# A change to a kernel

A Trainium2 kernel in raw Bass. Each change is traced through the code before it is run; then its result is given, and at the end why.

## The inputs

From the reference program:

~~~python
D_MODEL = 1024
BATCH = 1
SEQ = 512
DEPTH = 2
HEAD_DIM = 64
N_EVEN = (DEPTH + 1) // 2
N_ODD = DEPTH // 2
NORM_EPS = 1e-6
D_FF = ((8 * D_MODEL // 3 + 255) // 256) * 256
POOL_WINDOWS = (2, 4, 8, 16)
POOL_GROUPS = len(POOL_WINDOWS)
POOL_WIDTH = D_MODEL // 4
POOL_GC = POOL_WIDTH // POOL_GROUPS
ATTN_Q_HEADS = (3 * D_MODEL // 4) // HEAD_DIM
ATTN_KV_HEADS = ATTN_Q_HEADS // 3
GQA_GROUP = ATTN_Q_HEADS // ATTN_KV_HEADS
WINDOW = 128
ATTN_BLOCK = 128
ROPE_THETA = 10000.0
EVEN_IN = POOL_WIDTH + (ATTN_Q_HEADS + 2 * ATTN_KV_HEADS) * HEAD_DIM
EVEN_MIX = POOL_WIDTH + ATTN_Q_HEADS * HEAD_DIM
CONV_CH = D_MODEL // 2
CONV_K = 31
SSM_INNER = D_MODEL
SSM_HEAD_DIM = 64
SSM_HEADS = SSM_INNER // SSM_HEAD_DIM
SSM_GROUPS = 4
SSM_STATE = 128
SSM_CONV = 4
SSM_CHUNK = 128
SSM_XBC = SSM_INNER + 2 * SSM_GROUPS * SSM_STATE
ODD_IN = 2 * CONV_CH + SSM_INNER + SSM_XBC + 2 * SSM_HEADS
ODD_MIX = CONV_CH + SSM_INNER
GRID_W = 64
Q_BLOCK = 128
EPS = 1e-6
def setup_inputs(seed=0):
    out = dict(first_inputs(seed))
    for name, value in second_inputs(seed + 1).items():
        if name != "x":
            out[name + "_2"] = value
    return out
def setup_inputs(seed=0):
    import zlib
    import numpy as np
    out = dict(_drawn_inputs(seed))
    spreads = {}
    factors = {'ev_sink': 8.0,
     'cv_ln_b': 4.383,
     'ssm_conv_b': 2.782,
     'q_norm_g_2': 7.412,
     'k_norm_g_2': 7.501,
     'q_a_norm_g_2': 5.779}
    for name, (base, spread) in spreads.items():
        noise = np.random.default_rng([zlib.crc32(name.encode()), seed]).standard_normal(out[name].shape)
        drawn = base * np.exp(spread * noise) if base else spread * noise
        out[name] = jnp.asarray(drawn.astype(out[name].dtype))
    for name, factor in factors.items():
        out[name] = (out[name] * factor).astype(out[name].dtype)
    return out
~~~

## The kernel

This version passes the check below. Parts that the changes do not touch are left out, as marked.

~~~python
from collections import namedtuple
from contextlib import ExitStack
import concourse.bass as bass
import numpy as np
from concourse import mybir
P = 128
S = 512
D = 1024
KD = D // P
F = 2816
NF = F // P
EPS = 1e-6
# ... lines 13 to 25 left out
ACCS = 5
# ... lines 27 to 75 left out
        self.tiles = 0
# ... lines 77 to 87 left out
    def at(self, name):
        return self.marks.get(name, 0)
    def copy(self):
        k = Counts()
        k.blocks, k.tiles, k.hidden, k.sums, k.squares = self.blocks, self.tiles, self.hidden, self.sums, self.squares
# ... lines 93 to 114 left out
        return self.early_tile + j if j < self.skip else self.tile + j - self.skip
class Chain:
    def __init__(self, eng, sem):
        self.eng, self.sem, self.n = eng, sem, 0
    def step(self, ins):
        self.n += 1
        ins.then_inc(self.sem, 1)
        return self.n
    def link(self, ins):
        self.eng.wait_ge(self.sem, self.step(ins))
def build(nc, t, stop=99):
    with ExitStack() as ctx:
        def sb(name, shape, dt=F32):
            return ctx.enter_context(nc.sbuf_tensor(name, shape, dt))
        def sem(name):
            return ctx.enter_context(nc.semaphore(name))
        def over(under, *tensors):
            with ExitStack() as same:
                return [same.enter_context(nc.sbuf_tensor(name, shape, dt)) for name, shape, dt in tensors]
        x = sb("x", [P, KD, S])
        y, = over("xh", ("y", [P, KD, S], F32))
        o_e, = over("xh, xl", ("o_e", [P, WEIGHTS, 640], F32))
        x_hi, = over("xh, xl", ("x_hi", [P, 8, 1024], F32R))
        xh = sb("xh", [P, KD, S], F32R)
        xl = sb("xl", [P, KD, S], F32R)
        w_raw, = over("w_lo", ("w_raw", [P, RING, 1024], F32))
        w_lo = sb("w_lo", [P, RING, 1024], F32R)
        w_hi = sb("w_hi", [P, RING, 1024], F32R)
        ident = sb("ident", [P, P])
        meancol = sb("meancol", [P, 6])
        gains = sb("gains", [P, 20, KD])
        stat = sb("stat", [P, 2, 48])
        red = sb("red", [P, 4, 12])
        tok = sb("tok", [P, 4, 6])
        sb("fill", [P, 48])
        sqsum = sb("sqsum", [P, S])
        tmp = sb("tmp", [P, 2, S])
        g_lo, = over("work", ("g_lo", [P, CONV_T, S], F32R))
        seventh_lo = over("work", ("work_gap", [P, 6, S], F32), ("seventh_lo", [P, 1024], F32R))[1]
        work = sb("work", [P, KD, S])
        sq = work[:, 6:8, :]
        factor = sqsum[:]
        sig, h = work[:, 0:2, :], work[:, 2:6, :]
# ... lines 158 to 164 stand in the diff
            ("e_nsink", [P, 6, 2], F32), ("e_mask", [P, 2, P], BF16), ("e_ident", [P, P], BF16), ("e_fill", [P, 64], BF16),
            ("e_pw", [P, 2, S], F32), ("e_u", [P, 2, S + 16], F32),
            ("e_a", [P, 2, S + 16], F32), ("e_qk", [P, 8, S], F32), ("e_v", [P, 2, S], F32),
            ("m_hi", [P, KD, S], F32R), ("m_lo", [P, KD, S], F32R))
        odd_fixed = [("o_tab", [P, 2 + 2 * P], F32), ("o_small", [P, 234], F32), ("o_a", [32, 2], F32),
                     ("o_r", [32, S], F32), ("o_dt", [P, 4, 32], F32), ("o_nr", [P, 4, 32], F32),
                     ("o_mask", [P, 2, P], BF16), ("identb", [P, P], BF16), ("o_r3", [96, S], BF16), ("o_part", [32, S], BF16),
                     ("o_pick", [96, 32], BF16), ("o_fill", [96, 96], BF16), ("o_x", [P, KD, S], F32), ("o_b", [P, SG, S], F32),
                     ("o_c", [P, SG, S], F32)]
        o_tab, o_small, o_a, o_r, o_dt, o_nr, o_mask, identb, o_r3, o_part, o_pick, _, o_x, o_b, o_c, o_xt, o_z, o_g, o_cv = over(
            "hh", *odd_fixed, ("o_xt", [P, 4, D], F32), ("o_z", [P, KD, S], F32), ("o_g", [P, CONV_T, S], F32),
            ("o_cv", [P, CONV_T, S], F32))
        y_lo, _, z_hi, g_hi = over("hh", *[(n + "_", s, d) for n, s, d in odd_fixed[:-2]], ("y_lo", [P, 2, SG, S], F32R),
                                   ("gap1", [P, 4, D], F32), ("z_hi", [P, KD, S], F32R), ("g_hi", [P, CONV_T, S], F32R))[-4:]
        o_y = over("hh", *[(n + "__", s, d) for n, s, d in odd_fixed], ("gap1_", [P, 4, D], F32), ("o_y", [P, KD, S], F32))[-1]
        o_at, o_bt, o_ct, o_kt = (work[:, 6, q * P:(q + 1) * P] for q in range(4))
        o_ln = work[:, 7, 0:P]
        o_sum, o_product = sqsum[:], tmp[:]
        tab2 = [("b_tab", [P, 4 * S + 2 * P], F32), ("b_small", [P, 64], F32)]
        head2 = [("c_hi", [P, QR + KR, S], F32R), ("c_lo", [P, QR + KR, S], F32R)]
        mid2 = [("b_qk", [P, RAWS, S], F32), ("b_va", [P, S], F32), ("b_partner", [P, 2, S], F32)]
        b_tab, b_small, c_hi, c_lo, b_qk, b_va, b_partner, b_qn, b_qr, b_kn, b_kr, b_vb = over(
            "hh", *tab2, *head2, *mid2, ("b_qn", [P, 4, S], F32), ("b_qr", [P, 2, S], F32), ("b_kn", [P, 4, S], F32),
            ("b_kr", [P, S], F32), ("b_vb", [P, 4, S], F32))
        hi_a = over("hh", ("hi_a", [P, 4, S], F32R))[0]
        hi_b = over("hh", ("b_gap", [P, 4 * S + 2 * P + 64], F32), ("b_gap2", [P, 2 * (QR + KR) * S], F32),
                    ("b_gap3", [P, (RAWS + 3) * S], F32), ("b_gap4", [P, 15 * S], F32), ("hi_b", [P, 5, S], F32R))[-1]
        qk_lo, _, qn_lo, _, kn_lo = over("hh", *[(n + "_l", s, d) for n, s, d in tab2 + head2], ("qk_lo", [P, RAWS, S], F32R),
                                         ("qk_gap", [P, 3 * S], F32), ("qn_lo", [P, 4, S], F32R), ("qr_gap", [P, 2 * S], F32),
                                         ("kn_lo", [P, 4, S], F32R))[4:]
        (ya_hi, ya_lo, b_turned, yb_hi, yb_lo, mm_hi, mm_lo) = over(
            "hh", *[(n + "_", s, d) for n, s, d in tab2], ("ya_hi", [P, 4, S], F32R), ("ya_lo", [P, 4, S], F32R),
            ("b_turned", [P, 2, S], F32), ("yb_hi", [P, 4, S], F32R), ("yb_lo", [P, 4, S], F32R),
            ("mm_hi", [P, KD, S], F32R), ("mm_lo", [P, KD, S], F32R))[2:]
        c_raw = over("hh", *[(n + "__", s, d) for n, s, d in tab2 + head2 + mid2], ("c_raw", [P, QR + KR, S], F32))[-1]
        hidden = [("ph", [P, 8, S], F32R), ("pl", [P, 8, S], F32R), ("sh", [P, 4, 3 * HALF], F32R), ("sl", [P, 4, 3 * HALF], F32R)]
        ph, pl, sh, sl, extra_lo, y_tok = over("hh", *hidden, ("extra_lo", [P, 7, 1024], F32R), ("y_tok", [P, 4, D], F32))
        extra_raw = over("hh", *[(n + "_", s, d) for n, s, d in hidden], ("extra_raw", [P, 7, 1024], F32))[-1]
        hh = sb("hh", [P, NF, S], F32R)
        hl = sb("hl", [P, NF, S], F32R)
        with ExitStack() as same:
            scores = [same.enter_context(nc.psum_tensor(f"scores{i}", [P, 2, S], F32)) for i in range(2)]
# ... lines 207 to 209 left out
        bank = [ctx.enter_context(nc.psum_tensor(f"bank{i}", [P, S], F32)) for i in range(8)]
# ... lines 211 to 214 left out
        blocks_done, acc_drained = sem("blocks_done"), sem("acc_drained")
# ... lines 216 to 221 left out
        dve_step = sem("dve_step")
# ... lines 223 to 231 left out
        side_done, raw_copied, rotated = sem("side_done"), sem("raw_copied"), sem("rotated")
        partner_moved = [sem(f"partner_moved{i}") for i in range(2)]
# ... lines 234 to 266 left out
        def drained(n):
            return ACCS + n + 1
# ... lines 269 to 293 left out
        def round_to(act, n):
            for g in range(rounded[0], min(n, len(widths))):
# ... lines 296 to 302 left out
                act.activation(hi_of(g, whole(g)), src, ACT.Copy).then_inc(w_rounded, 1)
                rounded[0] = g + 1
        def round_piece(act, g, at, width):
# ... lines 306 to 309 left out
            ins = act.activation(hi_of(g, part), raw_of(g, part), ACT.Copy)
            if at + width == widths[g]:
                ins.then_inc(w_rounded, 1)
# ... lines 313 to 315 left out
        def rest_block(pool, g):
# ... lines 317 to 323 left out
            for at in range(0, widths[g], PIECE):
                part = slice(at, min(at + PIECE, widths[g]))
                ins = pool.tensor_tensor(lo_of(g, part), raw_of(g, part), hi_of(g, part).bitcast(F32), ALU.subtract)
            ins.then_inc(w_rest, 1)
        def idle_pe(pe, to, n):
            for _ in range(n):
                pe.matmul(to[:, 0:P], ident[:], ident[:], start=True, stop=True, skip_group_check=True)
# ... lines 331 to 339 left out
        def sum_squares(pe, src, first, mean=0, to=STAT):
            for n in range(4):
                mm = pe.matmul(bank[to][:, n:n + 1], src[:, n * P:(n + 1) * P], meancol[:, mean:mean + 1],
                               start=first and n == 0, stop=True, skip_group_check=True)
            mm.then_inc(squares_summed, 1)
        def spread(pe, c, to=SPREAD):
            pe.wait_ge(rstd_ready, c.norms + 1)
            for n in range(4):
                mm = pe.transpose(bank[to][:, n * P:(n + 1) * P], stat[:, 1, n:n + 1].to_broadcast([P, P]), ident[:])
# ... lines 349 to 383 left out
        def tail_pe(pe, k, e, parts):
            T, g = k.tiles, k.blocks
            for h in range(2):
                pe.wait_ge(acc_drained, acc_free(T + h))
                n = 0
                for b, (hi, lo) in enumerate(parts):
                    if h == 0:
                        pe.wait_ge(w_rest, rest_done(g + b))
                    for q in range(len(hi)):
# ... lines 393 to 396 left out
                        mm = three(pe, bank[(T + h) % ACCS][:, 0:HALF], g + b, q, hi[q][:, half(h)], lo[q][:, half(h)],
# ... lines 398 to 405 left out
        def tail_square_act(act, c, e, h):
            act.wait_ge(*((half_done, e.at("half")) if h == 0 else (blocks_done, block_done(e.blocks - 1))))
            src = bank[(e.tiles - 2 + h) % ACCS][:, 0:HALF]
            act.activation(sq[:, 1, half(h)], src, ACT.Square).then_inc(y_squared, 1)
        def tail_copy_dve(dve, e, h, y):
            src = bank[(e.tiles - 2 + h) % ACCS][:, 0:HALF]
            dve.wait_ge(y_squared, e.at("ysq") - 1 + h)
            dve.tensor_copy(y[:, KD - 1, half(h)], src).then_inc(acc_drained, 1)
        def grow_dve(dve, ch, e, gain, y, low):
# ... lines 415 to 417 left out
            def scaled(i):
# ... lines 419 to 423 left out
                at[i] = ch.step(dve.scalar_tensor_tensor(
                    out=tmp[:, i // 2 % 2, half(i % 2)], in0=y[:, k, half(h)], scalar=gains[:, gain, k:k + 1],
                    in1=bank[SPREAD + h][:, 0:HALF], op0=ALU.mult, op1=ALU.mult))
            scaled(0)
            for i in range(2 * KD):
                h, k = divmod(i, KD)
                dve.wait_ge(dve_step, at[i])
                dve.tensor_tensor(x[:, k, half(h)], x[:, k, half(h)], tmp[:, i // 2 % 2, half(i % 2)], ALU.add)\
# ... lines 432 to 443 left out
        def pre_dve(dve, ch, e, gain, mode, prev):
# ... lines 445 to 461 left out
            for k in range(1, KD):
                ins = dve.tensor_tensor(sqsum[:], work[:, 0, :] if k == 1 else sqsum[:], work[:, k, :], ALU.add)
                if k < KD - 1:
                    ch.link(ins)
                else:
                    ins.then_inc(x_added, 1)
            rstd(dve, c)
            ch.link(dve.tensor_copy(factor, bank[SPREAD][:]))
        def pre_act(act, e, gain, mode, ends=None):
            c, L = e.copy(), e.blocks
# ... lines 472 to 480 left out
            for i in range(2 * KD):
# ... lines 482 to 486 left out
                act.activation(xh[:, k, half(h)], x[:, k, half(h)], ACT.Copy, scale=gains[:, gain, k:k + 1])\
                   .then_inc(xh_ready, 1)
                act.activation(work[:, k, half(h)], x[:, k, half(h)], ACT.Square).then_inc(x_squared, 1)
# ... lines 490 to 501 left out
                if i == (3 if first else 1):
                    round_to(act, L + OPEN)
                if i == KD:
                    round_to(act, L + (FIRST if first else FIRST - 1))
                if i == 2 * KD - 3:
                    round_to(act, L + FIRST)
            round_to(act, L + RING)
            std(act, c, 1)
        def pre_pe(pe, e, mode, opened):
            B, T = e.blocks, e.tiles
# ... lines 512 to 519 left out
            def high(i, tiles):
                h, k = divmod(i, KD)
                for j in tiles:
                    out, cols = bank[(T + j) % ACCS][:, half(h)], slice(k * P, (k + 1) * P)
                    pe.matmul(out, hi_of(B + j, cols), xh[:, k, half(h)], start=k == 0, stop=False)
                    pe.matmul(out, lo_of(B + j, cols), xh[:, k, half(h)], start=False, stop=False)
            def low(i, tiles):
                h, k = divmod(i, KD)
                pe.wait_ge(xl_ready, c.xn + i + 1)
                for j in tiles:
                    out, cols = bank[(T + j) % ACCS][:, half(h)], slice(k * P, (k + 1) * P)
# ... lines 531 to 555 left out
            for j in range(opened, FIRST):
                pe.wait_ge(acc_drained, acc_free(T + j))
                pe.wait_ge(w_rest, rest_done(B + j))
                for k in range(KD):
# ... lines 560 to 564 left out
                    mm = three(pe, bank[(T + j) % ACCS][:], B + j, k, xh[:, k, :], xl[:, k, :], k == 0, k == KD - 1)
# ... lines 566 to 582 left out
        def squares_pool(pool, ch, src, which, ready, done=None):
            for k in which:
# ... lines 585 to 589 left out
                ins = pool.tensor_tensor(sqsum[:], sqsum[:], sq[:, k % 2, :], ALU.add)
                if done is not None and k == which[-1]:
                    ins.then_inc(done, 1)
                else:
                    ch.link(ins)
        def norm_dve(dve, c, src, gain, to):
            dve.wait_ge(spread_ready, c.norms + 1)
            def scaled(k):
                if k >= 2:
                    dve.wait_ge(xl_ready, c.xn + k - 1)
                dve.scalar_tensor_tensor(
                    out=tmp[:, k % 2, :], in0=src[:, k, :], scalar=gain(k),
                    in1=bank[to][:], op0=ALU.mult, op1=ALU.mult).then_inc(xn_ready, 1)
            scaled(0)
            for k in range(KD):
# ... lines 605 to 607 left out
                dve.tensor_tensor(xl[:, k, :], tmp[:, k % 2, :], xh[:, k, :].bitcast(F32), ALU.subtract)\
# ... lines 609 to 625 left out
        def y_dve(dve, c, m, blk):
            dve.wait_ge(blocks_done, block_done(blk))
            dve.tensor_copy(y[:, m, :], bank[(c.tiles + m) % ACCS][:]).then_inc(acc_drained, 1)
# ... lines 629 to 637 left out
        def row_act(act, e, q, g, t):
            n, row = 2 * e.at("tok") + 4 * g, 2 * g + t
            junk = tmp[:].rearrange("p a s -> p (a s)")
# ... lines 641 to 663 left out
        def scale_row_act(act, e, g, t):
# ... lines 665 to 667 left out
            act.activation(y_tok[:, row, cols], y_tok[:, row, cols], ACT.Copy, scale=tok[:, row, 4:5]).then_inc(tok_scaled, 1)
# ... lines 669 to 699 left out
        def parts(kind, c):
            found, at, tile, pair = [], c.blocks, c.tiles, c.hidden // 2
            early = early_tile = skip = 0
            for p, nf in enumerate(PARTS[kind]):
# ... lines 704 to 708 left out
                at, tile, pair = q.down + len(DOWN_BLOCKS), q.out + ACCS, pair + q.pairs
# ... lines 710 to 716 left out
        def mlp_end(c, kind):
            last = parts(kind, c)[-1]
            c.blocks, c.tiles = last.down + len(DOWN_BLOCKS), last.out + ACCS
# ... lines 720 to 730 left out
        def out_bank(q, prod, g):
            n = out_tile(q.final, prod, g)
            return bank[STAT] if n is None else bank[(q.out + n) % ACCS]
# ... lines 734 to 834 left out
        def mlp_act(act, c, e, kind):
# ... lines 836 to 846 left out
            def round_pair(q, j):
# ... lines 848 to 850 left out
                act.activation(ph[:, 2 * j:2 * j + 2, :], h[:, at:at + 2, :], ACT.Copy).then_inc(pair_rounded, 1)
                act.wait_ge(pair_summed, 4 * pair + 4)
                act.activation(sh[:, j, :], s_raw, ACT.Copy).then_inc(pair_rounded, 1)
# ... lines 854 to 893 left out
        def mlp_dve(dve, c, kind):
# ... lines 895 to 908 left out
            def drain(q, prod, g):
                row, half_m = {1: (0, 0), 2: (0, 0), 3: (0, 1), 6: (0, 1), 5: (1, 1), 7: (1, 1), 4: (1, 0)}[prod]
                to = y_tok[:, 2 * g + row, half_m * S:(half_m + 1) * S]
# ... lines 912 to 916 left out
                if (g, row, half_m) in last:
                    dve.wait_ge(*last[g, row, half_m])
                    ins = dve.tensor_tensor(to, to, src, ALU.add)
                else:
                    ins = dve.tensor_copy(to, src)
                last[g, row, half_m] = read_wait(q, prod, g)
                ins.then_inc(last[g, row, half_m][0], 1)
# ... lines 924 to 940 left out
            def drain_up(q, n):
                if kind == "ffn":
# ... lines 943 to 945 left out
                    dve.tensor_tensor(sig[:, hn % 2, :], bank[q.acc(2 * n) % ACCS][:], factor, ALU.mult).then_inc(acc_drained, 1)
# ... lines 947 to 949 left out
                    dve.tensor_tensor(h[:, hn % 4, :], bank[q.acc(2 * n + 1) % ACCS][:], factor, ALU.mult).then_inc(acc_drained, 1)
# ... lines 951 to 953 left out
                else:
                    dve.wait_ge(blocks_done, block_done(q.block(n)))
                    dve.wait_ge(h_ready, hn - 1)
                    dve.scalar_tensor_tensor(out=sig[:, hn % 2, :], in0=bank[q.acc(n) % ACCS][:], scalar=0.0,
# ... lines 958 to 995 left out
        def stream_sp(sp, g, arr, n, at=None, then=None):
# ... lines 997 to 1010 left out
        def project(pe, c, tile, parts):
            pe.wait_ge(acc_drained, acc_free(tile))
            for b, (hi, lo) in enumerate(parts):
                products(pe, bank[tile % ACCS][:], take_block(pe, c), hi, lo, b == 0, b == len(parts) - 1)
# ... lines 1015 to 1029 left out
        def out_dve(dve, ch, c, nblk, g0, y, first=0):
            if first == 0:
                y_begin(dve, ch)
            for m in range(first, KD - 1):
                dve.wait_ge(blocks_done, block_done(g0 + nblk * m + nblk - 1))
                dve.tensor_copy(y[:, m, :], bank[(c.tiles + m) % ACCS][:]).then_inc(acc_drained, 1)
# ... lines 1036 to 1099 left out
        def attend_dve(dve, ch, c, units, turned, early=()):
# ... lines 1101 to 1139 left out
        def attend_act(act, c, units, turned, extra=()):
            n = len(units)
            for s in range(n + BEHIND + 2):
                if 0 <= s - BEHIND < n:
# ... lines 1144 to 1147 left out
                    act.activation(turned[g % 2][:, 0, 0:u["keys"]], bank[TURNED][:, 0:u["keys"]], ACT.Copy)\
                       .then_inc(copied_a, 1)
                if s < n:
# ... lines 1151 to 1157 left out
                    for side in range(2):
                        scale = u["scale"] if u["col"] is None else stat[:, 0, u["col"] + side:u["col"] + side + 1]
                        ins = act.activation(pbuf[:, g % 4, side, 0:u["keys"]], scores[g % 2][:, side, 0:u["keys"]], ACT.Exp,
                                             bias=r[:, 2 + side:3 + side], scale=scale,
                                             accum_out=r[:, 4 + side:5 + side])
                    ins.then_inc(probs_ready, 1)
# ... lines 1164 to 1166 left out
                if 0 <= e < n and units[e]["n"] == 3:
                    u, g, hd = units[e], c.units + e, c.heads + units[e]["head"]
                    act.wait_ge(attended, g + 1)
                    act.activation(u["hi"], bank[HEADS[hd % 2]][:], ACT.Copy).then_inc(head_rounded, 1)
# ... lines 1171 to 1199 left out
        even_turned = [tmp, e_u[:, :, 0:S]]
        e_vt = work[:, 0:2, :]
        def even_sp(sp, c):
            def tables():
                if c.blocks:
                    sp.wait_ge(blocks_done, block_done(c.blocks - 1))
                sp.dma_start(e_tab[:, 0:2432], t["tab_even"]).then_inc(tables_loaded, 16)
# ... lines 1207 to 1210 left out
        def even_end(c):
# ... lines 1212 to 1214 left out
            c.add("raw", 8)
            c.add("rotated", 8)
            attend_end(c, even_units())
            out_end(c)
        def even_pe(pe, c, e):
            k = Counts()
            k.blocks = c.blocks + FIRST
            for n, (kind, i) in list(enumerate(EVEN_TILES))[FIRST:]:
                tile = c.tiles + n
                out = bank[tile % ACCS][:]
                if kind in ("lin", "val"):
                    project(pe, k, tile, [xs_of(xh, xl, KD)])
                elif kind == "turn":
                    pe.wait_ge(acc_drained, acc_free(tile))
                    pe.wait_ge(acc_drained, drained(c.tiles + EVEN_TILES.index(("val", i))))
                    for m in range(4):
                        mm = pe.transpose(out[:, m * P:(m + 1) * P], e_vt[:, i, m * P:(m + 1) * P], ident[:])
                    mm.then_inc(side_done, 1)
                else:
                    pe.wait_ge(acc_drained, acc_free(tile))
                    pe.wait_ge(pooled, i + 1)
                    pe.wait_ge(tables_loaded, 48)
                    pe.matmul(out, e_wg[:, i, :], e_pw[:, i, :], start=True, stop=True).then_inc(side_done, 1)
            pe.wait_ge(acc_drained, drained(c.tiles + len(EVEN_TILES) - 1))
            pe.wait_ge(rotated, 8)
            units = even_units()
            B, T = c.blocks + 12, c.tiles + len(EVEN_TILES)
            def columns_of(ks):
                for q in ks:
                    for m in range(OPEN):
                        mm = three(pe, bank[(T + m) % ACCS][:], B + m, q, m_hi[:, q, :], m_lo[:, q, :],
                                   q == 0, q == KD - 1)
                        if q == KD - 1:
                            mm.then_inc(blocks_done, 1)
            def pooled_part():
                pe.wait_ge(head_split, c.heads + len(units) // 4 - 1)
                pe.wait_ge(pool_split, 2)
                pe.wait_ge(w_rest, rest_done(B + OPEN - 1))
                columns_of((0,))
            attend_pe(pe, c, units, even_turned, {len(units) + BEHIND - 1: pooled_part, len(units) + BEHIND: lambda: columns_of((1,))})
            pe.wait_ge(head_split, c.heads + len(units) // 4 - 1)
            columns_of(range(2, KD - 1))
            pe.wait_ge(head_split, c.heads + len(units) // 4)
            columns_of((KD - 1,))
            k.blocks, k.tiles = B + OPEN, T + OPEN
            out_pe(pe, k, e, [xs_of(m_hi, m_lo, KD)], OPEN)
        def even_act(act, c):
            g = c.blocks
            for n, (kind, i) in enumerate(EVEN_TILES):
                if kind in ("lin", "val"):
                    if n >= FIRST:
                        round_ahead(act, g)
# ... lines 1267 to 1280 stand in the diff
            attend_act(act, c, even_units(), even_turned)
            k = c.copy()
            k.tiles += len(EVEN_TILES)
            out_act(act, k, 1, c.blocks + 12, y)
        def even_dve(dve, ch, c):
            dve.wait_ge(tables_loaded, 48)
            def constants():
                ch.link(dve.tensor_scalar(e_nsink[:].rearrange("p j a -> p (j a)"), e_small[:, 2:14], -1.0, None, ALU.mult))
                ch.link(dve.tensor_copy(e_ident[:], ident[:]))
                ch.link(dve.tensor_copy(e_mask[:, 0, :], e_tab[:, 2 * S:2 * S + P]))
                ch.link(dve.tensor_copy(e_mask[:, 1, :], e_tab[:, 2 * S + 2 * P:2 * S + 3 * P]))
            def tables():
                for q in range(2):
                    ch.link(dve.tensor_tensor(e_tab[:, q * S:(q + 1) * S], e_tab[:, q * S:(q + 1) * S], bank[SPREAD][:], ALU.mult))
            side = c.at("side")
            def pools(i):
                dve.wait_ge(acc_drained, drained(c.tiles + 1))
                u, a, b = e_u[:, i, :], e_a[:, 0, :], e_a[:, 1, :]
                W = S + 16
                ch.link(dve.tensor_tensor(a[:, 1:W], u[:, 0:W - 1], u[:, 1:W], ALU.add))
                rows = slice(HD, P) if i == 0 else slice(0, P)
                ch.link(dve.tensor_tensor(b[rows, 2:W - 1], a[rows, 1:W - 2], a[rows, 3:W], ALU.add))
                if i == 1:
                    ch.link(dve.tensor_tensor(a[:, 4:W - 3], b[:, 2:W - 5], b[:, 6:W - 1], ALU.add))
                    ch.link(dve.tensor_tensor(b[HD:P, 8:W - 8], a[HD:P, 4:W - 12], a[HD:P, 12:W - 4], ALU.add))
                ch.link(dve.tensor_tensor(e_pw[0:HD, i, :], a[0:HD, 8:8 + S], e_tab[0:HD, 1408 + i * S:1408 + (i + 1) * S], ALU.mult))
                ch.link(dve.tensor_tensor(e_pw[HD:P, i, :], b[HD:P, 8:8 + S], e_tab[HD:P, 1408 + i * S:1408 + (i + 1) * S], ALU.mult))
                dve.tensor_tensor(e_pw[:, i, :], e_pw[:, i, :], u[:, 8:8 + S], ALU.subtract).then_inc(pooled, 1)
# ... lines 1309 to 1316 stand in the diff
                    continue
                n = EVEN_TILES.index((kind, i))
                src = bank[(c.tiles + n) % ACCS][:]
                if kind == "lin" and i < 2:
                    dve.wait_ge(blocks_done, block_done(c.blocks + i))
                    dve.tensor_tensor(e_u[:, i, 8:8 + S], src, factor, ALU.mult).then_inc(acc_drained, 1)
                    if i == 1:
                        tables()
                        ch.link(dve.memset(e_u[:, :, 0:8], 0.0))
                        ch.link(dve.memset(e_u[:, :, 8 + S:], 0.0))
                elif kind == "lin":
                    dve.wait_ge(raw_copied, c.at("raw") + i - 1)
                    dve.tensor_tensor(e_qk[:, i - 2, :], src, e_tab[:, 0:S], ALU.mult).then_inc(acc_drained, 1)
                    if i in (5, 7):
                        pools((i - 5) // 2)
                elif kind == "grp":
                    side += 1
                    dve.wait_ge(side_done, side)
                    dve.wait_ge(rotated, turns)
                    dve.tensor_scalar(tmp[:, i, :], src, e_small[:, i:i + 1], None, ALU.mult).then_inc(acc_drained, 1)
                    dve.wait_ge(pool_rounded, i + 1)
                    dve.tensor_tensor(m_lo[:, i, :], tmp[:, i, :], m_hi[:, i, :].bitcast(F32), ALU.subtract)\
                       .then_inc(pool_split, 1)
                    dve.wait_ge(pool_split, i + 1)
                elif kind == "turn":
                    side += 1
                    dve.wait_ge(side_done, side)
                    dve.tensor_copy(e_v[:, i, :], src).then_inc(acc_drained, 1)
                else:
                    dve.wait_ge(blocks_done, block_done(c.blocks + 10 + i))
                    dve.tensor_tensor(e_vt[:, i, :], src, factor, ALU.mult).then_inc(acc_drained, 1)
                    if i == 0:
                        constants()
            dve.wait_ge(acc_drained, drained(c.tiles + len(EVEN_TILES) - 1))
            dve.wait_ge(rotated, 8)
            attend_dve(dve, ch, c, even_units(), even_turned)
            k = c.copy()
            k.tiles += len(EVEN_TILES)
            out_dve(dve, ch, k, 1, c.blocks + 12, y)
        SIGN, BACK, MASK_F, MASK_B = 0, 1, 2, 2 + P
        CW, CB_, LG, LB, SW, SB, DS, NG, DTB, ALOG = 0, 124, 128, 132, 136, 200, 216, 224, 232, 233
        LAST = 2 * CONV_T + 25
# ... lines 1359 to 1371 left out
        DWC = 5
# ... lines 1373 to 1382 left out
        def odd_pool(pool, c):
# ... lines 1384 to 1423 left out
            for i in range(CONV_T):
                pool.tensor_tensor(o_cv[:, i, :], o_cv[:, i, :], tmp[:, 0, :], ALU.subtract).then_inc(centered, 1)
# ... lines 1426 to 1429 left out
            for i in range(CONV_T):
                pool.tensor_tensor(o_cv[:, i, :], o_cv[:, i, :], tmp[:, 1, :], ALU.mult).then_inc(normed, 1)
# ... lines 1432 to 1455 left out
        def scan_banks(T):
            free = [(T + i) % ACCS for i in range(ACCS)]
            return free[0:2], (free[2], free[4]), ((5, 6), (7, free[3]))
        def odd_pe(pe, c, e):
            k = c.copy()
            k.blocks += FIRST
            rows = work[0:32, 2, :]
            for at, (kind, n) in enumerate(ORDER_ODD):
                tile = c.tiles + at
                out = bank[tile % ACCS]
# ... lines 1466 to 1485 left out
            T = c.tiles + len(ORDER_ODD)
# ... lines 1487 to 1554 left out
            B = c.blocks + ODD_LINS
            first = [bank[(T + m) % ACCS][:] for m in range(2)]
# ... lines 1557 to 1583 left out
            for q in range(CONV_T + KD):
# ... lines 1585 to 1587 left out
                mm = three(pe, bank[(T + 2) % ACCS][:], B + 4 + b, at, hi[q], lo[q], q == 0, q == CONV_T + KD - 1)
# ... lines 1589 to 1591 left out
        def odd_act(act, c):
            act.wait_ge(odd_loaded, 32)
            act.activation(o_a[:, 0:1], o_small[0:32, ALOG:ALOG + 1], ACT.Exp).then_inc(a_ready, 1)
            B, T = c.blocks, c.tiles
            def product(q):
                if q >= 2:
                    act.wait_ge(conv_tap, q)
                act.activation(o_product[:, q % 2, :], o_g[:, 3, :], ACT.Copy, scale=tap_weight(3, TAPS[q + 1]))\
                   .then_inc(conv_product, 1)
            for at, (kind, n) in enumerate(ORDER_ODD):
                if kind == "turn":
                    half, q = divmod(n, 4)
                    act.wait_ge(turns_done, n + 1)
                    act.activation(o_xt[:, q, half * S:(half + 1) * S], bank[(T + at) % ACCS][:], ACT.Copy).then_inc(x_turned, 1)
                if kind != "lin":
                    continue
                tile = bank[(T + at) % ACCS][:]
                i = n - XBCS[0]
                if n in XBCS:
                    act.wait_ge(xbc_drained, i + 1)
                    act.activation(tile, work[:, 2 + i % 2, :], ACT.Identity, bias=o_small[:, SB + i:SB + i + 1],
# ... lines 1613 to 1620 left out
                if n in GLUS and GLUS.index(n) % 2 == 1:
                    i = GLUS.index(n) // 2
                    act.wait_ge(acc_drained, drained(T + at))
                    act.activation(work[:, i % 2, :], work[:, i % 2, :], ACT.Sigmoid).then_inc(glu_done, 1)
# ... lines 1625 to 1644 left out
            def round_y(j):
                act.wait_ge(gated, j + 1)
                act.activation(z_hi[:, j, :], o_x[:, j, :], ACT.Copy, scale=o_small[:, NG + j:NG + j + 1]).then_inc(y_rounded, 1)
            def gate_g(i):
# ... lines 1649 to 1651 left out
                act.activation(tmp[:, i % 2, :], o_cv[:, i, :], ACT.Silu, bias=o_small[:, LB + i:LB + i + 1],
                               scale=o_small[:, LG + i:LG + i + 1]).then_inc(g_silu, 1)
                act.wait_ge(g_silu, i + 1)
                act.activation(g_hi[:, i, :], tmp[:, i % 2, :], ACT.Copy).then_inc(g_rounded, 1)
            act.activation(red[:, 0, 11:12], meancol[:, 0:1], ACT.Exp)
            for i in range(CONV_T - 1):
                act.wait_ge(conv_made, i + 1)
                act.activation(o_cv[:, i, :], bank[DWC + i][:], ACT.Copy).then_inc(conv_copied, 1)
# ... lines 1660 to 1683 left out
            for j in range(KD):
                act.wait_ge(xn_ready, c.at("xnr") + j + 1)
                act.activation(xh[:, j, :], tmp[:, j % 2, :], ACT.Copy).then_inc(xh_ready, 1)
# ... lines 1687 to 1692 left out
        def odd_dve(dve, ch, c):
            B, T = c.blocks, c.tiles
# ... lines 1695 to 1704 left out
            def tap():
# ... lines 1706 to 1710 left out
                ins = conv(dve, i, j, bank[DWC + i][:])
                if j == TAPS[-1]:
                    ins.then_inc(conv_made, 1)
                else:
                    last[i] = ch.step(ins)
            A, Bq, C, Dq = (work[0:32, q, :] for q in (2, 3, 4, 5))
            side = c.at("side")
            for at, (kind, n) in enumerate(ORDER_ODD):
                src = bank[(T + at) % ACCS]
# ... lines 1720 to 1756 left out
                if n in GLUS:
                    i, gate = divmod(GLUS.index(n), 2)
                    dst = work[:, i % 2, :] if gate else o_g[:, i, :]
                    dve.tensor_tensor(dst, src[:], factor, ALU.mult).then_inc(acc_drained, 1)
                    if gate:
                        dve.wait_ge(glu_done, i + 1)
                        ins = dve.tensor_tensor(o_g[:, i, :], o_g[:, i, :], work[:, i % 2, :], ALU.mult)
                        if i < CONV_T - 1:
                            ch.link(ins)
                        else:
                            ins.then_inc(g_made, 1)
# ... lines 1768 to 1770 left out
                if n in XBCS:
# ... lines 1772 to 1778 left out
                    src = work[:, 2 + i % 2, :]
# ... lines 1780 to 1783 left out
                    for j, (a, b, d) in ((0, (2, S, -2)), (1, (1, S, -1)), (3, (0, S - 1, 1))):
# ... lines 1785 to 1787 left out
                        ins = dve.scalar_tensor_tensor(out=o[:, a:b], in0=src[:, a + d:b + d], scalar=w(j), in1=o[:, a:b],
                                                       op0=ALU.mult, op1=ALU.add)
                        if j < 3:
                            at = ch.step(ins)
                        else:
                            ins.then_inc(xbc_convolved, 1)
# ... lines 1794 to 1825 left out
            for s in range(1, n + LAG + 2, 2):
                if s == 4 * MEAN_K - 1:
                    dve.wait_ge(mean_ready, 1)
                    dve.tensor_copy(tmp[:, 0, :], bank[cb[MEAN_K % 2]][:]).then_inc(norm_copied, 1)
                elif s == 4 * SPREAD_K - 1:
                    dve.wait_ge(spread_ready, c.norms + 1)
                    dve.tensor_copy(tmp[:, 1, :], bank[cb[SPREAD_K % 2]][:]).then_inc(norm_copied, 1)
                if s < n:
# ... lines 1834 to 1838 left out
                    for part, cols in ((slice(0, wide), slice(st * P, S)), (slice(wide, 640), slice(0, (st + 1) * P))):
                        e, size = both[:, :, part], part.stop - part.start
                        ins = dve.tensor_tensor(e, e, bank[cb[u % 2]][:, cols].unsqueeze(1).broadcast_to([P, 2, size]), ALU.mult)
                    ins.then_inc(weighted, 1)
# ... lines 1843 to 1850 left out
            def split_g(i):
                dve.wait_ge(g_rounded, i + 1)
                dve.tensor_tensor(g_lo[:, i, :], tmp[:, i % 2, :], g_hi[:, i, :].bitcast(F32), ALU.subtract).then_inc(g_split, 1)
# ... lines 1854 to 1869 left out
            for m in range(2):
                ch.link(dve.tensor_copy(tmp[:, m, :], bank[STAT][:]))
                ch.link(dve.tensor_tensor(tmp[:, m, :], tmp[:, m, :], bank[(T2 + m) % ACCS][:], ALU.mult))
                dve.tensor_tensor(o_y[:, m, :], tmp[:, m, :], bank[7 - m][:], ALU.add).then_inc(acc_drained, 1)
# ... lines 1874 to 1891 left out
        def moves(layer, r):
            def pieces(item):
                return 4 if item[0] == "rot" else 8
            return 16 * (layer * sum(map(pieces, ROTS2[r % 2::2])) + sum(map(pieces, ROTS2[r % 2:r + 1:2])))
# ... lines 1896 to 1901 left out
        LATENTS = [(b_qn, qn_lo, 0, hi_b[:, 0, :]), (b_kn, kn_lo, 0, hi_b[:, 1, :]), (b_qn, qn_lo, 1, hi_b[:, 2, :]), (b_kn, kn_lo, 1, hi_b[:, 3, :]),
# ... lines 1903 to 1928 left out
        mix2_turned = [tmp, b_turned]
# ... lines 1930 to 1944 left out
        def mix2_end(c):
# ... lines 1946 to 1948 left out
            c.add("rotated", len(ROTS2))
# ... lines 1950 to 1961 left out
        def b_sq(q):
            return work[:, 3 + q % 5, :]
        b_vt = work[:, 1, :]
# ... lines 1965 to 1971 left out
        def mix2_pe(pe, c, e):
# ... lines 1973 to 1993 left out
            for kind, i in ORDER2:
# ... lines 1995 to 2000 left out
                out = bank[tile % ACCS][:]
# ... lines 2002 to 2048 left out
            pe.wait_ge(rotated, c.at("rotated") + len(ROTS2))
# ... lines 2050 to 2063 left out
            late = k.tiles % ACCS in HEADS
            def gate():
                if k.tiles % ACCS in HEADS:
# ... lines 2067 to 2071 left out
            for m in range(KD):
# ... lines 2073 to 2077 left out
                for q, (hi, lo) in enumerate(((ya_hi, ya_lo), (yb_hi, yb_lo))):
                    pe.wait_ge(acc_drained, acc_free(k.tiles))
                    out = bank[k.tiles % ACCS][:]
# ... lines 2081 to 2093 left out
            for q in range(2):
                pe.wait_ge(acc_drained, acc_free(k.tiles + q))
                slots.append(take_block(pe, k))
                for j in range(KD - 1):
                    three(pe, bank[(k.tiles + q) % ACCS][:], slots[q], j, mm_hi[:, j, :], mm_lo[:, j, :], j == 0, False)
            pe.wait_ge(merged_split, KD * (c.at("tables") + 1))
            for q in range(2):
                three(pe, bank[(k.tiles + q) % ACCS][:], slots[q], KD - 1, mm_hi[:, KD - 1, :], mm_lo[:, KD - 1, :], False, True)\
# ... lines 2102 to 2104 left out
        def round_grouped(act, i):
            act.activation(GROUPED_HI[i], b_qk[:, i, :], ACT.Copy).then_inc(grouped_rounded, 1)
        def mix2_act(act, c, layer):
            g = c.blocks
            T = c.tiles
            n = -1
            def move(r):
# ... lines 2112 to 2114 left out
                if r >= 2:
                    act.wait_ge(rotated, c.at("rotated") + r - 1)
                for to in range(0, P, wide):
                    at = to + wide if to // wide % 2 == 0 else to - wide
                    act.dma_start(b_partner[to:to + wide, r % 2, :], src[at:at + wide, :]).then_inc(partner_moved[r % 2], 16)
            for kind, i in ORDER2:
# ... lines 2121 to 2126 left out
                if (kind, i) == ("upn", 1):
                    act.wait_ge(rotated, c.at("rotated") + ROTS2.index(("rot", 3)) + 1)
                    round_grouped(act, 4)
                    round_grouped(act, 0)
                if (kind, i) == ("kn", 1):
                    act.wait_ge(rotated, c.at("rotated") + len(ROTS2))
# ... lines 2133 to 2147 left out
                elif kind == "spread" and i >= RAWS:
                    for q in range(QR if i == RAWS else KR):
# ... lines 2150 to 2154 left out
                        act.activation(c_hi[:, j, :], tmp[:, j % 2, :], ACT.Copy).then_inc(xh_ready, 1)
            k = c.copy()
            def round_latent(j):
                src, _, at, to = LATENTS[j]
                act.activation(to, src[:, at, :], ACT.Copy).then_inc(latent_rounded, 1)
# ... lines 2160 to 2166 left out
            for m in range(KD):
                for q in range(2):
# ... lines 2169 to 2171 left out
                    act.activation(work[:, q, :], work[:, q, :], ACT.Sigmoid,
# ... lines 2173 to 2176 left out
                act.activation(mm_hi[:, m, :], work[:, 2, :], ACT.Copy).then_inc(merged_rounded, 1)
            k.tiles = T + 4 * KD
            out_act(act, k, 1, g, y)
        def mix2_pool(pool, c):
            L = c.at("tables")
            def split_grouped(i):
                if i == 1:
                    pool.wait_ge(grouped_split, SPLITS * L + 2)
                pool.wait_ge(grouped_rounded, SPLITS * L + i + 2)
                pool.tensor_tensor(qk_lo[:, i, :], b_qk[:, i, :], GROUPED_HI[i].bitcast(F32), ALU.subtract)\
                    .then_inc(grouped_split, 1)
            def split_latent(j):
                src, lo, at, hi = LATENTS[j]
                pool.wait_ge(latent_rounded, len(LATENTS) * L + j + 1)
                pool.tensor_tensor(lo[:, at, :], src[:, at, :], hi.bitcast(F32), ALU.subtract).then_inc(latent_split, 1)
            extra = {at + 2: (lambda j=j: split_latent(j)) for j, at in enumerate(LATENT_AT)}
            extra.update({at: (lambda i=at + 1: split_grouped(i)) for at in range(3)})
            attend_pool(pool, c, grouped_units() + latent_units(), extra)
        def mix2_dve(dve, ch, c):
            T, B, L = c.tiles, c.blocks, c.at("tables")
            side, rots = c.at("side"), c.at("rotated")
            dve.wait_ge(tables_loaded, 48 + 32 * (L + 1))
            xn = c.xn
            n, lins = -1, 0
            for kind, i in ORDER2:
                if kind == "add":
                    first, many = (0, QR) if i == CQ else (QR, KR)
                    dve.wait_ge(x_squared, c.at("sq") + first + many)
                    for q in range(first + 1, first + many):
                        ins = dve.tensor_tensor(b_sq(first), b_sq(first), b_sq(q), ALU.add)
                        if q < first + many - 1:
                            ch.link(ins)
                    ins.then_inc(c_added, 1)
                if kind == "sum":
                    if i in ROOTS2:
                        dve.wait_ge(std_ready, c.at("std") + 1 + list(ROOTS2).index(i))
                        dve.reciprocal(stat[:, 0, ROOTS2[i]], stat[:, 0, ROOTS2[i]]).then_inc(rstd2_ready, 1)
                    if i == GQ + 3:
                        dve.wait_ge(rstd2_ready, c.at("rstd2") + 2)
                        ch.link(dve.tensor_scalar(stat[:, 1, 8:40], stat[:, 0, 0:32], -HD ** -0.5, None, ALU.mult))
                        ch.link(dve.tensor_scalar(stat[:, 0, 0:32], stat[:, 0, 0:32], HD ** -0.5, None, ALU.mult))
                if kind in ("rot", "rotkr", "rotup"):
# ... lines 2219 to 2225 stand in the diff
                        ch.link(dve.scalar_tensor_tensor(out=work[:, 0, :], in0=b_partner[:, r % 2, :], scalar=b_small[:, 7:8],
                                                         in1=b_tab[:, SIN_A:SIN_A + S], op0=ALU.mult, op1=ALU.mult))
                        dve.wait_ge(x_squared, c.at("sq") + NORMS2.index(("qk", i)) + 1)
                        ch.link(dve.scalar_tensor_tensor(out=dst, in0=dst, scalar=b_small[:, 0:1],
                                                         in1=b_tab[:, COS_A:COS_A + S], op0=ALU.mult, op1=ALU.mult))
                    else:
                        ch.link(dve.tensor_tensor(work[:, 0, :], b_partner[:, r % 2, :], b_tab[:, sin:sin + S], ALU.mult))
                        ch.link(dve.tensor_tensor(dst, dst, b_tab[:, cos:cos + S], ALU.mult))
                    dve.tensor_tensor(dst, dst, work[:, 0, :], ALU.add).then_inc(rotated, 1)
                if kind in STEPS2:
                    continue
                n += 1
                src = bank[(T + n) % ACCS]
                if (kind, i) in LINS2:
                    dve.wait_ge(blocks_done, block_done(B + lins))
                    lins += 1
                if kind == "qk":
                    dve.tensor_tensor(b_qk[:, i, :], src[:], factor, ALU.mult).then_inc(acc_drained, 1)
                elif kind in ("cq", "kv"):
                    dve.tensor_tensor(c_raw[:, i if kind == "cq" else QR + i, :], src[:], factor, ALU.mult)\
                       .then_inc(acc_drained, 1)
                elif kind == "kr":
                    dve.tensor_tensor(b_kr[:], src[:], factor, ALU.mult).then_inc(acc_drained, 1)
                elif kind == "va":
                    dve.tensor_tensor(b_vt, src[:], factor, ALU.mult).then_inc(acc_drained, 1)
                elif kind == "turn":
                    side += 1
                    dve.wait_ge(side_done, side)
                    dve.tensor_copy(b_va[:], src[:]).then_inc(acc_drained, 1)
                elif kind == "spread" and i < RAWS:
                    side += 1
                    dve.wait_ge(side_done, side)
                    dve.scalar_tensor_tensor(out=b_qk[:, i, :], in0=b_qk[:, i, :], scalar=b_small[:, 1:2], in1=src[:],
                                             op0=ALU.mult, op1=ALU.mult).then_inc(acc_drained, 1)
                elif kind == "spread":
                    side += 1
                    dve.wait_ge(side_done, side)
                    many = QR if i == RAWS else KR
                    for q in range(many):
                        j = q if i == RAWS else QR + q
                        if j >= 2:
                            dve.wait_ge(xl_ready, xn + j - 1)
                        dve.scalar_tensor_tensor(out=tmp[:, j % 2, :], in0=c_raw[:, j, :], scalar=b_small[:, 2 + j:3 + j],
# ... lines 2269 to 2271 left out
                        dve.tensor_tensor(c_lo[:, j, :], tmp[:, j % 2, :], c_hi[:, j, :].bitcast(F32), ALU.subtract)\
                           .then_inc(xl_ready, 1)
                    dve.wait_ge(xl_ready, xn + j + 1)
                elif kind in ("upr", "upn"):
# ... lines 2276 to 2278 left out
                    else:
                        dve.wait_ge(up_done, 6 * L + u // 2 + 1)
                    dve.tensor_copy(b_qr[:, i, :] if kind == "upr" else b_qn[:, i, :], src[:]).then_inc(acc_drained, 1)
                elif kind == "kn":
                    if i == 3:
                        dve.wait_ge(blocks_done, block_done(B + len(LINS2) + 3))
                    else:
                        dve.wait_ge(up_done, 6 * L + 3 + i + 1)
                    dve.tensor_copy(b_kn[:, i, :], src[:]).then_inc(acc_drained, 1)
                    if i < 2:
                        j = (4, 0)[i]
                        dve.wait_ge(grouped_rounded, SPLITS * L + i + 1)
# ... lines 2291 to 2293 left out
            def values(first):
                for i in (first, first + 1):
                    dve.wait_ge(*((blocks_done, block_done(B + len(LINS2) + 4)) if i == 3 else (vb_done, 3 * L + i + 1)))
# ... lines 2297 to 2300 left out
            G, g = KD * L, B + len(LINS2) + 5
            for m in range(KD):
                for q in range(2):
                    dve.wait_ge(blocks_done, block_done(g + 3 * m + q))
                    dve.tensor_tensor(work[:, q, :], bank[(T + 4 * m + q) % ACCS][:], factor, ALU.mult).then_inc(acc_drained, 1)
# ... lines 2306 to 2309 left out
                dve.tensor_tensor(work[:, 2, :], work[:, 0, :], bank[(T + 4 * m + 2) % ACCS][:], ALU.mult).then_inc(acc_drained, 1)
                dve.tensor_tensor(work[:, 3, :], work[:, 1, :], bank[(T + 4 * m + 3) % ACCS][:], ALU.mult).then_inc(acc_drained, 1)
                dve.wait_ge(acc_drained, drained(T + 4 * m + 3))
                dve.tensor_tensor(work[:, 2, :], work[:, 2, :], work[:, 3, :], ALU.add).then_inc(merged, 1)
                dve.wait_ge(merged_rounded, G + m + 1)
                dve.tensor_tensor(mm_lo[:, m, :], work[:, 2, :], mm_hi[:, m, :].bitcast(F32), ALU.subtract)\
# ... lines 2316 to 2475 left out
        def _(dve):
            c = Counts()
            ch = Chain(dve, dve_step)
            dve.sem_inc(acc_drained, ACCS)
# ... lines 2480 to 2489 left out
            for at in (0, S):
                ins = dve.tensor_tensor(w_lo[:, 1, at:at + S], w_raw[:, 1, at:at + S], w_hi[:, 1, at:at + S].bitcast(F32), ALU.subtract)
            ins.then_inc(second_rest, 1)
# ... lines 2493 to 2548 left out
def lay_out(a):
# ... lines 2550 to 2596 left out
    ins, ups, kvs, gates, outs, smalls, fup, fdown = ([] for _ in range(8))
    for i in range(2):
        w = a["w_in_2"][i]
        kr = np.tile(w[:, 1408 + order_b], (1, 4))
        ins.append(tiles_of(np.concatenate([w[:, 768:1408], w[:, k_cols], w[:, q_cols], kr, w[:, 640:768]], 1)))
# ... lines 2602 to 2617 left out
    for name, parts in (("b_in", ins), ("b_up", ups), ("b_kv", kvs), ("b_gates", gates), ("b_out", outs),
# ... lines 2619 to 2632 left out
~~~

## The check

Each version is built for the chip and then run in the instruction-level simulator with its race detector on. The run must end, and the outputs must be finite and agree with the reference within bounds. A version can fail by a data race, a semaphore race, a deadlock, NaN or inf, wrong values, a read of memory that it has not written, or a refusal by the build. The simulator fills memory that was never written with NaN and refuses most reads of bytes that still belong to an earlier tile.

## Change 1, to the kernel above

~~~diff
--- before.py
+++ after.py
@@ -158,7 +158,7 @@
         s_raw = tmp[:].rearrange("p a s -> p (a s)")[:, 0:3 * HALF]
         seventh_raw = work[:, 6:8, :].rearrange("p a s -> p (a s)")
         pbuf = work[:].rearrange("p (g a) s -> p g a s", a=2)
-        raw, partner = work[:, 2:6, :], work[:, 6:8, :]
+        partner = work[:, 2:6, :]
         BF16 = mybir.dt.bfloat16
         e_tab, e_wg, e_small, e_nsink, e_mask, e_ident, _, e_pw, e_u, e_a, e_qk, e_v, m_hi, m_lo = over(
             "hh", ("e_tab", [P, 2560], F32), ("e_wg", [P, 2, P], F32), ("e_small", [P, 14], F32),
@@ -1267,14 +1267,13 @@
                     g += 1
                 if kind == "lin" and i >= 2:
                     act.wait_ge(blocks_done, block_done(g - 1))
-                    act.activation(raw[:, i % 4, :], bank[(c.tiles + n) % ACCS][:], ACT.Copy).then_inc(raw_copied, 1)
-                    act.wait_ge(raw_copied, c.at("raw") + i - 1)
-                    if i >= 4:
-                        act.wait_ge(rotated, i - 3)
+                    if i >= 6:
+                        act.wait_ge(rotated, i - 5)
                     for to in range(4):
                         at = to + 1 - 2 * (to % 2)
-                        act.dma_start(partner[32 * to:32 * to + 32, i % 2, :], raw[32 * at:32 * at + 32, i % 4, :])\
-                           .then_inc(partner_moved[i % 2], 16)
+                        ins = act.activation(partner[32 * to:32 * to + 32, i % 4, :],
+                                             bank[(c.tiles + n) % ACCS][32 * at:32 * at + 32, :], ACT.Copy)
+                    ins.then_inc(raw_copied, 1)
                 if kind == "grp":
                     act.wait_ge(acc_drained, drained(c.tiles + n))
                     act.activation(m_hi[:, i, :], tmp[:, i, :], ACT.Copy).then_inc(pool_rounded, 1)
@@ -1309,8 +1308,8 @@
             turns = 0
             for kind, i in EVEN_ORDER:
                 if kind == "rot":
-                    dve.wait_ge(partner_moved[i % 2], 64 * (i // 2))
-                    ch.link(dve.tensor_tensor(tmp[:, i % 2, :], partner[:, i % 2, :], e_tab[:, S:2 * S], ALU.mult))
+                    dve.wait_ge(raw_copied, c.at("raw") + i - 1)
+                    ch.link(dve.tensor_tensor(tmp[:, i % 2, :], partner[:, i % 4, :], e_tab[:, S:2 * S], ALU.mult))
                     dve.tensor_tensor(e_qk[:, i - 2, :], e_qk[:, i - 2, :], tmp[:, i % 2, :], ALU.add)\
                        .then_inc(rotated, 1)
                     turns += 1
@@ -2219,7 +2218,7 @@
                     r = ROTS2.index((kind, i))
                     dst, _ = rotated_tile(kind, i)
                     cos, sin = (COS_A, SIN_A) if kind == "rot" else (COS_B, SIN_B)
-                    dve.wait_ge(partner_moved[r % 2], 256 + moves(L, r))
+                    dve.wait_ge(partner_moved[r % 2], moves(L, r))
                     dve.wait_ge(rotated, rots)
                     rots += 1
                     if kind == "rot" and i < 4:
~~~

### Trace

1. The hunks in order.
 - Hunk 1 drops the view `raw` (work slots 2 to 5) and moves `partner` from work slots 6 and 7 to slots 2 to 5.
 - Hunk 2 (`even_act`) replaces one full-width copy, a self wait and four DMAs by four 32-partition copies from the accumulator bank into `partner[..., i % 4, :]`. `raw_copied` rises on the last one, and `rotated` is awaited at `i >= 6` with `i - 5`.
 - Hunk 3 (`even_dve`, "rot") waits for `raw_copied` instead of `partner_moved` and reads `partner[:, i % 4, :]`.
 - Hunk 4 (`mix2_dve`) drops the base 256 from the `partner_moved` wait.

2. Names first. The printed lines that used the view `raw` were the copy and the DMAs, and both are gone. `c.at("raw")` is a counter key and `w_raw`, `c_raw`, `s_raw` are other tensors. The odd layer's printed code does not use `partner`; mix2 uses its own `b_partner`. No printed use is left dangling.

3. Mapping. `at = to + 1 - 2 * (to % 2)` gives to=0 from block 1, 1 from 0, 2 from 3, 3 from 2. Output partitions 32*to to 32*to+31 come from input partitions 32*at to 32*at+31. That is the swap the four DMAs made, with the intermediate fp32 copy left out. Together the four cover all 128 partitions, so no byte of the slot stays unwritten. The values are the same fp32 numbers.

4. Is each new activation legal? ScalarE may read PSUM and write SBUF. Both sides have 32 partitions starting at 0, 32, 64 or 96, and 512 fp32 columns, which is one bank. Input and output start in different quadrants. The Trainium skill's SBUF page takes each operand's partitions from dim 0 of its own pattern, which these slices respect; it names no demand that input and output starts agree. The Vector page's held and hang rules concern Vector instructions, and the hang needs two SBUF inputs, so they do not reach this copy. A start at 32 or 96 with 32 partitions stays inside one quadrant.

5. Does one increment cover four copies? `ins.then_inc(raw_copied, 1)` sits after the loop, so `ins` is the to=3 copy. The Trainium skill's PSUM page calls the ScalarE queue strict FIFO, and the same form (two Exps, increment on the second) stands in `attend_act`. Count per i: i=2 gives raw+1, i=5 gives raw+4, i=9 gives raw+8. That agrees with `c.add("raw", 8)`.

6. The PSUM bank. For i=2, ACT waits `blocks_done` for g-1, then reads the bank four times. DVE's lin branch waits `raw_copied` >= raw+1 before it reads the same bank, so the two engines do not meet in it. DVE's read raises `acc_drained`, which frees the bank for PE. All four ACT reads come before that DVE read, so PE cannot overwrite under them.

7. Slot reuse. i%4 gives i=2 slot 2 (work 4), i=3 slot 3 (work 5), i=4 slot 0 (work 2), i=5 slot 1 (work 3), i=6 slot 2 again, and i=9 slot 1 again. At i=6 ACT waits `rotated` >= 1, at i=7 for 2, at i=9 for 4. The old wait of i-3 for a two-slot ring reused after i-2 means rot i-2 is the (i-3)th rotation, so rotation of tile j gives `rotated` = j-1. For i=6 the previous user is tile 2, needing 1; for i=9 it is tile 5, needing 4. The rotation reads `partner` in the product, `ch.link` waits for its completion, and only the following add raises `rotated`. The overwrite is ordered behind the read.

8. First writes against the pre-norm squares. `work[:, k, :]` is filled with squares and read by DVE's sum in `pre_dve`. Could the i=2 write to work 4 overtake that read? The old `raw[:, 2, :]` was work 4 as well, written by ACT at this very place. ACT ended `pre_act` with `std(act, c, 1)`, whose body is left out; the last DVE addition raises `x_added` on the way to those statistics. Slot, engine and moment are unchanged, so this ordering is not altered.

9. Does a longer life in slots 2 to 5 meet another writer? Before, `raw` was dead after its DMA; now a slot lives until the DVE rotation. `e_vt` is `work[:, 0:2, :]`, apart from it. `pbuf` slot 1 is work 2 and 3, and slot 2 is work 4 and 5. `even_pe` has `pe.wait_ge(rotated, 8)` before `attend_pe`, and ACT's Exp consumes scores made there. DVE also waits `rotated` 8 before `attend_dve`. The last partner read, tile 9, is thus finished before any probability is written. The vacated slots 6 and 7 only lose accesses.

10. The DVE rotation. For tile 2 it waits raw+1, where the old wait was 64 on `partner_moved[0]`. The lin branch has already met that value for the same tile. Does `e_qk` lose an order with its rotation? The write of `e_qk` is followed by the tmp product, whose `ch.link` waits for the product's completion before the add reads `e_qk`. The DMA wait was not needed for that pair, so nothing goes with it. `tmp[:, i % 2, :]` keeps its users, and "grp" still waits `rotated, turns`.

11. Deadlock. DVE's lin 6 needs raw+5, for which ACT needs `rotated` 1. In the old code ACT had to see 2 at tile 5 before it reached the copy of tile 6. Lin 9 now needs 4, where tile 8's old wait demanded 5 first. Each wait before a copy is weaker, so the DVE order that worked still works. The reordering of wait and copy inside one tile does not raise any of these.

12. The base. Even tiles 2 to 9 gave each parity four tiles of four DMAs at 16, which is 4*4*16 = 256. Those increments are gone, and `256 + moves(L, r)` becomes `moves(L, r)`. With DEPTH 2 there is one even layer, so 256 was the whole contribution. For L=0, r=0, a "rot" entry gives 4*16 = 64, just the DMAs that `move(0)` issues. Reuse of a parity is still guarded by ACT's `rotated` wait of r-1. The new wait is neither early nor unreachable.

13. Removed transitive waits. ACT formerly waited for `rotated` up to 6 and now only up to 4. Its later `m_hi` copy waits `acc_drained` for the grp tile, and attention is gated as in step 9. No printed ACT access needed the lost distance.

14. Weighing. No fault was found. The riskiest new access is the copy of tile 6 into the slot that tile 2's rotation reads, closed by `act.wait_ge(rotated, i - 5)` with the linked product. The remaining doubt is the quadrant-crossing activation, which no stated rule forbids, and left-out users of `partner_moved` or `raw`. The forecast is that the version passes.

Verdict before the run: it passes the check (chance of passing: 88 in 100).

### Result

The version passed the check. It also gave the right result on a Trainium2 chip.

## Why change 1 passed

A near version failed with a data race:

~~~text
RaceCondition: Single-core race (core 0)
WRITE(work) without proper synchronization with prior op READ(work) which is DVE instruction #313, but this WRITE is only synchronized with DVE instructions through #305.
Prior Instruction I-29052 : DVE TensorTensor wait:S[raw_copied]>=1 out=[dt.float32@tmp_set:[[1024, 128], [1, 512]]] in=[dt.float32@work_set+2048:[[4096, 128], [1, 512]], dt.float32@e_tab_set+512:[[2560, 128], [1, 512]]] op=AluOpType.mult  update:S[dve_step]++1
Current Instruction I-24078 : ACT Activation wait:S[blocks_done]>=93 out=[dt.float32@work_set+2048:[[4096, 32], [1, 512]]] in=[dt.float32@bank0_set+16384:[[512, 32], [1, 512]], 0, 1, 0] func=ActivationFunctionType.Copy 
~~~

From that version to this one:

~~~diff
--- before.py
+++ after.py
@@ -1268,4 +1268,6 @@
                 if kind == "lin" and i >= 2:
                     act.wait_ge(blocks_done, block_done(g - 1))
+                    if i >= 6:
+                        act.wait_ge(rotated, i - 5)
                     for to in range(4):
                         at = to + 1 - 2 * (to % 2)
~~~

The easiest place to break is the reuse of a `partner` slot. Tiles 2 to 9 share four slots through `i % 4`, so ACT's copy of tile 6 writes work slot 4, which DVE's product for tile 2 reads. Two lines keep this right: `if i >= 6: act.wait_ge(rotated, i - 5)`. At i=6 ACT needs `rotated` 1. DVE raises that on the add that follows the product, and `ch.link` has already waited for the product to finish. At i=9 the wait is for 4, which tile 5's rotation gives.

The near version lacks just those two lines, and its run shows what they prevent. The prior instruction is a DVE multiply with `wait:S[raw_copied]>=1` that reads `work_set+2048`, which is work slot 4 and fits tile 2. The current one is an ACT Copy of 32 partitions into `work_set+2048`, waiting only for `blocks_done`. It was synchronized with DVE through #305, while the read is #313. ACT's other wait there, `blocks_done`, follows PE's matmuls and does not cover the DVE read of `partner`. The rule comes from the code and the message: a slot that one engine reads may be rewritten by another engine only after a wait that covers its last reader.

The trace in hindsight. The forecast was right. Step 7 decided it: it recounted the slots and matched `rotated` >= i - 5 with the rotation of tile i - 4. Step 11 holds as well, with its phrase "tile 8's old wait demanded 5 first": the old wait stood after the tile's copy, and tile 8's was 8 - 3 = 5, so it did precede the copy of tile 9. Step 8 rested on the left-out body of `std` and on the old write to the same slot. The result settles the doubt of steps 4 and 14 about copies whose input and output start in different quadrants, and the doubt about left-out users of `raw` and `partner_moved`.

To carry over. When a DMA hop through a staging buffer is replaced by direct engine copies into a ring of slots, recount the ring depth against the reuse wait: the writer of tile i must wait for the count raised after the last read of tile i minus the depth.
